# A change to a kernel

A Trainium2 kernel in raw Bass. Each change is traced through the code before it is run; then its result is given, and at the end why.

## The inputs

From the reference program:

~~~python
D_MODEL = 2048
BATCH = 1
SEQ = 512
DEPTH = 1
CHUNK = 64
SB_BLOCK = 128
N_MEM = 256
D_MIX = D_MODEL
N_GROUPS = 4
GROUP_WIDTH = D_MIX // N_GROUPS
N_GROUP_HEADS = 4
HEAD_DIM = GROUP_WIDTH // N_GROUP_HEADS
GLA_DK = HEAD_DIM // 2
GLA_LOWRANK = 16
GLA_NORMALIZER = 16.0
DN_CONV = 4
ROPE_THETA = 10000.0
N_CROSS_HEADS = 4
CROSS_HEAD_DIM = D_MODEL // N_CROSS_HEADS
D_FF = 4 * D_MODEL
NORM_EPS = 1e-6
RET_COLS = (GROUP_WIDTH, GROUP_WIDTH, GROUP_WIDTH, GROUP_WIDTH)
GLA_COLS = (N_GROUP_HEADS * GLA_DK, N_GROUP_HEADS * GLA_DK, GROUP_WIDTH, GROUP_WIDTH, GLA_LOWRANK)
SB_COLS = (GROUP_WIDTH, GROUP_WIDTH, GROUP_WIDTH)
DN_COLS = (3 * GROUP_WIDTH, GROUP_WIDTH, N_GROUP_HEADS, N_GROUP_HEADS)
IN_SPLITS = RET_COLS + GLA_COLS + SB_COLS + DN_COLS
D_IN = sum(IN_SPLITS)
kernel_name = "hybrid_parallel_group_streaming_encoder"
_drawn_inputs = setup_inputs
def setup_inputs(seed: int = 0) -> dict:
    key = jax.random.key(seed)
    ks = jax.random.split(key, 21)
    f32 = jnp.float32
    nrm = lambda k, shape, scale: jax.random.normal(k, shape, f32) * scale
    gain = lambda k, shape: 1.0 + 0.02 * jax.random.normal(k, shape, f32)
    offset = jax.random.randint(ks[2], (BATCH, 1), 0, 4096, dtype=jnp.int32)
    positions = offset + jnp.arange(SEQ, dtype=jnp.int32)[None, :]
    dt0 = jnp.exp(jax.random.uniform(ks[9], (DEPTH, N_GROUP_HEADS), f32,
                                     minval=math.log(1e-3), maxval=math.log(1e-1)))
    return {
        "x": jax.random.normal(ks[0], (BATCH, SEQ, D_MODEL), f32),
        "mem": jax.random.normal(ks[1], (BATCH, N_MEM, D_MODEL), f32),
        "positions": positions,
        "ln_mix": gain(ks[3], (DEPTH, D_MODEL)),
        "w_in": nrm(ks[4], (DEPTH, D_MODEL, D_IN), D_MODEL ** -0.5),
        "gla_w_up": nrm(ks[5], (DEPTH, GLA_LOWRANK, N_GROUP_HEADS * GLA_DK), GLA_LOWRANK ** -0.5),
        "gla_b_up": nrm(ks[6], (DEPTH, N_GROUP_HEADS * GLA_DK), 0.02),
        "dn_conv_w": nrm(ks[7], (DEPTH, DN_CONV, 3 * GROUP_WIDTH), DN_CONV ** -0.5),
        "dn_a_log": jnp.log(jax.random.uniform(ks[8], (DEPTH, N_GROUP_HEADS), f32, minval=1.0, maxval=16.0)),
        "dn_dt_bias": dt0 + jnp.log(-jnp.expm1(-dt0)),
        "mix_head_norm": gain(ks[10], (DEPTH, D_MIX)),
        "w_mix_out": nrm(ks[11], (DEPTH, D_MIX, D_MODEL), D_MIX ** -0.5),
        "ln_cross": gain(ks[12], (DEPTH, D_MODEL)),
        "ln_mem": gain(ks[13], (DEPTH, D_MODEL)),
        "w_cross_q": nrm(ks[14], (DEPTH, D_MODEL, D_MODEL), D_MODEL ** -0.5),
        "w_cross_kv": nrm(ks[15], (DEPTH, D_MODEL, 2 * D_MODEL), D_MODEL ** -0.5),
        "w_cross_o": nrm(ks[16], (DEPTH, D_MODEL, D_MODEL), D_MODEL ** -0.5),
        "ln_mlp": gain(ks[17], (DEPTH, D_MODEL)),
        "w_mlp_up": nrm(ks[18], (DEPTH, D_MODEL, D_FF), D_MODEL ** -0.5),
        "w_mlp_down": nrm(ks[19], (DEPTH, D_FF, D_MODEL), D_FF ** -0.5),
        "ln_final": gain(ks[20], (D_MODEL,)),
    }
def setup_inputs(seed=0):
    import zlib
    import numpy as np
    out = dict(_drawn_inputs(seed))
    spreads = {}
    factors = {'ln_mix': 2.877,
     'gla_b_up': 8.0,
     'mix_head_norm': 4.556,
     'ln_cross': 8.0,
     'ln_mem': 8.0,
     'ln_mlp': 10.645,
     'ln_final': 8.301}
    for name, (base, spread) in spreads.items():
        noise = np.random.default_rng([zlib.crc32(name.encode()), seed]).standard_normal(out[name].shape)
        drawn = base * np.exp(spread * noise) if base else spread * noise
        out[name] = __import__('jax').numpy.asarray(drawn.astype(out[name].dtype))
    for name, factor in factors.items():
        out[name] = (out[name] * factor).astype(out[name].dtype)
    return out
~~~

## The kernel

This version passes the check below. Parts that the changes do not touch are left out, as marked.

~~~python
import math
from contextlib import ExitStack
import concourse.bass as bass
from concourse import mybir
F32 = mybir.dt.float32
F32R = mybir.dt.float32r
I32 = mybir.dt.int32
ALU = mybir.AluOpType
ACT = mybir.ActivationFunctionType
AX = mybir.AxisListType
P = 128
EPS = 1e-6
HOP, SEG = "hop", "segment"
# ... lines 14 to 20 left out
    def at(self, d=0):
# ... lines 22 to 33 left out
class Chain:
    def __init__(self, eng, sem):
        self.eng, self.sem, self.count = eng, sem, Count()
    def put(self, ins):
        ins.then_inc(self.sem, 1)
        self.count.step()
    def sync(self):
        self.eng.wait_ge(self.sem, self.count.at())
    def link(self, ins):
        self.put(ins)
        self.sync()
# ... lines 45 to 50 left out
special_in vec_in small_in pos_in slab_hi slab_lo slab_mul slab_out consts heads_done x_in2 x_in3
# ... lines 52 to 54 left out
dn_inv dn_qk dn_dd dn_dt dn_masked dn_at dn_pair dn_tok dn_x dn_zero dn_ct dn_u dn_uev dn_v dn_uw dn_uwev dn_eg
# ... lines 56 to 62 left out
def build(nc, x_cols, mem_cols, positions, w_in, gla_w_up, dn_a_log, dn_dt_bias,
          w_mix_out, w_cross_q, w_cross_kv, w_cross_o, w_small, vec_cols, conv_cols,
          w_mlp_up, w_mlp_down, ln_final, inv_freq, out, park="Internal"):
    D, S = x_cols.shape
    NMEM = mem_cols.shape[1]
    KT, NT, MT = D // P, S // P, NMEM // P
# ... lines 69 to 97 left out
    C_BUP = CONV * 3 * NH
    C_N = C_BUP + 2
    KV0 = 1 + 4 * NH + 4 * NH + 6 * NH // 2 + 6 * NH // 2
# ... lines 101 to 106 stand in the diff
    w_cqt_v, w_co_v = (w[0].rearrange("(h d p) n -> p h d n", d=NH, p=P) for w in (w_cross_q, w_cross_o))
    w_dn_v = w_mlp_down[0].rearrange("(c j e p) n -> e p c j n", j=HM, e=2, p=P)
    def dram(name, shape):
# ... lines 110 to 115 left out
    with ExitStack() as ctx:
        def alloc(scope):
            return lambda name, shape, dt=F32: scope.enter_context(nc.sbuf_tensor(name, shape, dt))
        on = {name: ctx.enter_context(nc.semaphore(name)) for name in SEMS}
# ... lines 120 to 130 left out
        M = [ctx.enter_context(nc.psum_tensor(f"mix_ps{j}", [P, S], F32)) for j in range(6)]
# ... lines 132 to 140 left out
        sb = alloc(ctx)
# ... lines 142 to 145 left out
        with ExitStack() as scope:
            sb = alloc(scope)
            stage = sb("stage", [P, 2, 6, S])
            rows = sb("rows", [P, S])
# ... lines 150 to 159 left out
        sb = alloc(ctx)
# ... lines 161 to 164 left out
        sb = alloc(ctx)
# ... lines 166 to 178 left out
        sb = alloc(ctx)
# ... lines 180 to 182 left out
        ident = sb("ident", [P, P])
# ... lines 184 to 192 left out
        sb = alloc(mix)
        tri_round = sb("tri_round", [P, P], F32R)
        tri_incl = sb("tri_incl", [P, P])
# ... lines 196 to 201 stand in the diff
            sb("mixers_below", [P, 20 * S])
            oacc = sb("oacc", [P, S])
        sb = alloc(mix)
# ... lines 205 to 221 left out
        with ExitStack() as scope:
# ... lines 223 to 229 left out
            dn_lt = sb("dn_lt", [P, S])
            dn_at = sb("dn_at", [P, S])
            dn_ctt = sb("dn_ctt", [P, 2, S])
            dn_xx = sb("dn_xx", [P, S])
            dn_xt = sb("dn_xt", [P, S])
# ... lines 235 to 245 stand in the diff
            b_all = sb("b_all", [P, 2, S])
            gla_t = sb("gla_t", [P, 2, S])
            restart = sb("restart", [P, S])
# ... lines 249 to 281 left out
        sb = alloc(ctx)
# ... lines 283 to 314 left out
        FINAL_ORDER = [(2, 0), (3, 0), (2, 1), (3, 1), (0, 0), (1, 0), (0, 1), (1, 1)]
        SUM_AT = {T1: 0, T2: 2, T3: 4, T4: 6}
        def halves_of(t, n, which):
# ... lines 318 to 325 stand in the diff
        def score_ps(j):
            bank, at = SC[j]
# ... lines 328 to 330 left out
        def _(sp):
# ... lines 332 to 471 left out
        def _(pool):
            chain = Chain(pool, on["pool_chain"])
            pool.dma_start(convs[:], conv_cols).then_inc(on["vec_in"], 16)
            chain.put(nc.gpsimd.memset(ident[:], 0.0))
            chain.put(nc.gpsimd.memset(ones[:], 1.0))
            chain.put(nc.gpsimd.memset(eps_col[:], EPS))
            chain.sync()
            nc.gpsimd.affine_select(out=ident[:], in_=ident[:], compare_op=ALU.not_equal, fill=1.0, base=0,
                                    pattern=[[-1, P]], channel_multiplier=1).then_inc(on["consts"], 1)
# ... lines 481 to 488 left out
            def triangle(t, sign, base, op):
                chain.link(nc.gpsimd.memset(t.bitcast(F32), 1.0))
                chain.put(nc.gpsimd.affine_select(out=t, in_=t.bitcast(F32), compare_op=op, fill=0.0, base=base,
                                                  pattern=[[-sign, P]], channel_multiplier=sign))
            triangle(tri_round[:], 1, 0, ALU.is_ge)
            chain.put(nc.gpsimd.memset(ones_round[:].bitcast(F32), 1.0))
            triangle(tri_incl[:], -1, 0, ALU.is_ge)
            triangle(tri_strict[:], -1, 0, ALU.is_gt)
            for n, h in enumerate(LEVELS):
                nb = P // (2 * h)
                chain.link(nc.gpsimd.memset(lvl_mask[:, n], 0.0))
                upper = lvl_mask[:, n].rearrange("p (b two h) -> p b two h", two=2, h=h)[:, :, 1, :]
                chain.link(nc.gpsimd.memset(upper, 1.0))
                chain.link(nc.gpsimd.affine_select(out=upper, in_=upper, compare_op=ALU.is_ge, fill=0.0, base=0,
                                                   pattern=[[-2 * h, nb], [0, h]], channel_multiplier=1))
# ... lines 504 to 509 stand in the diff
            chain.link(nc.gpsimd.iota(dist[:], pattern=[[1, S]], base=0, channel_multiplier=-1,
                                      allow_small_or_imprecise_dtypes=True))
            nc.gpsimd.memset(pos_rowf[:], 0.0).then_inc(on["dist_ready"], 1)
            slabs, heads = Count(5), Count()
            def park_y(tile):
                pool.wait_ge(on["heads_done"], heads.at(2))
                slot = heads.first % 2
                pool.dma_start(y_park[bass.ds(tile, 1), :, :].rearrange("a p s -> p a s"),
                               ytile[:, slot:slot + 1, :]).then_inc(y_parked[slot], 16)
# ... lines 519 to 531 left out
            with pool.Fori(0, NH // 2) as i:
                slabs.enter(i, 8)
                heads.enter(i, 2)
# ... lines 535 to 553 stand in the diff
            slabs.leave(NH // 2)
            heads.leave(NH // 2)
            for par in range(2):
# ... lines 557 to 607 left out
            def sum_squares(park=False, squared=xsq):
                for k in range(KT):
# ... lines 610 to 615 left out
                    else:
                        pool.wait_ge(on["xacc_ready"], squares.at())
                        ins = nc.gpsimd.tensor_tensor(xacc[:], xacc[:], squared[:, k % 2], ALU.add)
# ... lines 619 to 630 left out
            def sum_hidden(p, buf):
# ... lines 632 to 636 left out
                nc.gpsimd.tensor_tensor(s4, a12, s2, ALU.subtract).then_inc(on["u_summed"], 1)
# ... lines 638 to 662 left out
            pool.dma_start(b12[:].rearrange("p j n -> p (j n)"),
                           ln_final.rearrange("(a d) -> a d", a=1).broadcast_to([P, D])).then_inc(on["vec_in"], 16)
# ... lines 665 to 673 left out
        def _(pe):
            slabs, act, act_out, heads, levels = Count(), Count(), Count(), Count(), Count()
            mm = nc.tensor.matmul
# ... lines 677 to 708 left out
            def turn(dst, src, done, n=NT):
                for t in range(n):
                    last = nc.tensor.transpose(dst[:, t * P:(t + 1) * P], src(t), ident[:])
# ... lines 712 to 714 left out
            def norm_sum():
                pe.wait_ge(on["sq_ready"], heads.at(1))
                mm(M[1][:], ones[:], sq[:], start=True, stop=True).then_inc(on["norm_sum"], 1)
            def scores(k, q, done):
                for j in range(NT):
                    last = mm(score_ps(j), k[:, j * P:(j + 1) * P], q[:, j * P:S], start=True, stop=True)
                last.then_inc(on[done], 1)
            def attend(weights):
                pe.wait_ge(on["vtok_ready"], heads.at(1))
                for j in range(NT):
                    last = mm(M[0][:, j * P:S], vtok[:, j], packed(weights, j), start=j == 0, stop=j == NT - 1)
                last.then_inc(on["o_ready"], 1)
            pe.wait_ge(on["consts"], 1)
            def opening_total():
                for _ in range(11):
                    yield HOP
                pe.wait_ge(on["o_add"], KT)
                mm(M[0][:], ones[:], oacc[:], start=True, stop=True).then_inc(on["opening_pe"], 1)
                yield SEG
            def tables():
                pe.wait_ge(on["opening_dve"], 1)
                pe.wait_ge(on["opening_act"], 1)
                mm(M[0][:], ones[0:1, :], pos_rowf[:], start=True, stop=True).then_inc(on["opening_pe"], 1)
# ... lines 738 to 740 left out
                for n, r in enumerate((BETA, DECAY)):
                    for t in range(NT):
                        last = nc.tensor.transpose(M[1 + n][:, t * NH:(t + 1) * NH], rows[r:r + NH, t * P:(t + 1) * P],
                                                   ident[r:r + NH, r:r + NH])
# ... lines 745 to 764 left out
            def delta_norms(hd):
                for n, t in enumerate((dn_gb, dn_dt)):
                    pe.wait_ge(on["dn_sq"], hd * 2 + (n + 1))
                    mm(M[n][:], ones[:], t[:], start=True, stop=True).then_inc(on["dn_l2"], 1)
# ... lines 769 to 774 left out
            def delta(par, hd):
# ... lines 776 to 780 left out
                for n, half in enumerate((slice(P // 2, P), slice(0, P // 2))):
                    last = mm(M[n][:], ones_round[half, :], dn_rows[half, :], start=True, stop=True)
# ... lines 783 to 787 left out
                for c in range(NT):
                    mm(tile(M[2], c), tile(k, c), tile(k, c), start=True, stop=True)
                    last = mm(tile(M[3], c), tile(k, c), tile(q, c), start=True, stop=True)
# ... lines 791 to 800 stand in the diff
                                  halves_of(tile(dn_xx, c), n, 0), start=True, stop=True)
                    last.then_inc(on["dn_u"], 1)
                    yield HOP
                    yield HOP
                    pe.wait_ge(on["dn_uev"], hd * 6 + n)
                    for c in range(NT):
                        if n == 5:
                            mm(halves_of(tile(M[3], c), n, 0), tile(dn_xt, c), halves_of(tile(dn_uu, c), n, 0), start=True,
                               stop=True)
                        rows = slice(0, P if n < 6 else P // 2)
# ... lines 811 to 819 stand in the diff
                    else:
                        yield HOP
                        yield HOP
                pe.wait_ge(on["dn_x"], hd * 7 + 7)
                pe.wait_ge(on["dn_bvk"], hd + 1)
                for c in range(NT):
                    mm(tile(M[2], c), tile(dn_xt, c), tile(dn_bv, c), start=True, stop=True)
                    last = mm(tile(M[3], c), tile(dn_kbe, c), tile(dn_xt, c), start=True, stop=True)
# ... lines 828 to 831 left out
                pe.wait_ge(on["dn_masked"], hd + 1)
                pe.wait_ge(on["dn_inv"], hd * 2 + 4)
                for c in range(NT):
                    if c:
                        pe.wait_ge(on["dn_state"], hd * 3 + c)
                        mm(M[4][:, 0:P], tile(dn_wt, c), dn_st[:], start=True, stop=True).then_inc(on["dn_ws"], 1)
                        mm(tile(M[0], c), dn_st[:], tile(dn_qg, c), start=True, stop=False)
                        yield HOP
                        pe.wait_ge(on["dn_vnew"], hd * 3 + c)
                    v_new = dn_vn[:] if c else tile(dn_uu, 0)
                    if c < NT - 1:
                        mm(M[5][:, 0:P], tile(dn_kdec, c), v_new, start=True, stop=True).then_inc(on["dn_ds"], 1)
                    last = mm(tile(M[0], c), v_new, tile(dn_at, c), start=c == 0, stop=True)
# ... lines 845 to 855 left out
            def gla_logits():
                pe.wait_ge(on["up_in"], 16)
                for p in range(2):
                    mm(M[p][:], gla_up[:, p * P:(p + 1) * P], rows[0:RANK, :], start=True, stop=True).then_inc(
                        on["gla_z"], 1)
            def gla(par):
# ... lines 862 to 869 left out
                for c in range(NT):
                    for hh in range(2):
                        last = mm(cut(M[2 + hh], c, c + 1), cut(half(k, hh), c, c + 1),
# ... lines 873 to 879 left out
                for n in range(9):
                    for _ in range((7 - 3 * par, 2)[n] if n < 2 else 3 if n % 2 else 5):
# ... lines 882 to 884 left out
                    ps = [M[4 + hh] if n % 2 == 0 else M[2 + hh] for hh in range(2)]
                    if n == 1:
                        pe.wait_ge(on["gla_lvout"], par * 8 + 1)
                    elif n in (2, 3):
                        pe.wait_ge(on["gla_topout"], par * 2 + n - 1)
                    elif n >= 4:
                        pe.wait_ge(on["gla_lvout"], par * 8 + n - 2)
                    for c in range(2 if n < 2 else NT):
                        for hh in range(2):
                            if n == 0:
                                last = mm(cut(ps[hh], 2 * c, 2 * c + 2), cut(half(qk, hh), c, c + 1),
                                          cut(half(qk, hh), 2, 4), start=True, stop=True)
                            elif n == 1:
                                last = mm(cut(ps[hh], c, c + 1), cut(half(qk, hh), 2 * c, 2 * c + 1),
# ... lines 899 to 929 left out
            def stick(par):
                for hh in range(2):
# ... lines 932 to 934 left out
                    if hd == 2:
                        pe.wait_ge(on["mem_add"], KT)
                        mm(M[1][:, 0:NMEM], ones[:], macc[:], start=True, stop=True).then_inc(on["mem_total"], 1)
# ... lines 938 to 1011 left out
            def total(n):
# ... lines 1013 to 1015 left out
                mm(M[5][:], ones[:], xacc[:], start=True, stop=True).then_inc(on["x_total"], 1)
# ... lines 1017 to 1174 left out
        def _(act):
# ... lines 1176 to 1178 left out
            RET_LINKS, DN_LINKS = 6, 13
            def split_hi():
# ... lines 1181 to 1185 left out
                fn(w_hi[:, slot], w_raw[:, slot], ACT.Copy).then_inc(on["slab_hi"], 1)
# ... lines 1187 to 1199 left out
            def values(bank):
                act.wait_ge(on["vt_ready"], heads.at(1))
                fn(vtok[:].rearrange("p t s -> p (t s)"), bank[:], ACT.Copy).then_inc(on["vtok_ready"], 1)
# ... lines 1203 to 1217 left out
            fn(small(w_hi), small(w_raw), ACT.Copy).then_inc(on["slab_hi"], 1)
            for q in range(4):
                act.wait_ge(x_in[q], 16)
                for k in range(4 * q, 4 * q + 4):
                    fn(act_hi[:, k], x_t[:, k], ACT.Copy, scale=vecs[:, V_MIX + k:V_MIX + k + 1]).then_inc(on["xg_hi"], 1)
                if q < 3:
                    square_x(q)
            def opening():
# ... lines 1226 to 1228 left out
                act.wait_ge(on["consts"], 1)
# ... lines 1230 to 1232 left out
            def tables():
                b, a = slice(BETA, BETA + NH), slice(DECAY, DECAY + NH)
# ... lines 1235 to 1237 left out
                chain.put(fn(sq[b], rows[b], ACT.Exp, scale=-1.0))
                chain.put(fn(cols[a, 22:23], cols[a, 20:21], ACT.Exp))
                chain.link(fn(gtmp[a], rows[a], ACT.Identity, bias=cols[a, 21:22]))
# ... lines 1241 to 1246 left out
                for h in range(NH):
                    last = fn(ret_dec[:, h], dist[:], ACT.Exp, scale=LOG_GAMMA[h])
                    if h < NH - 1:
                        chain.put(last)
# ... lines 1251 to 1253 left out
                chain.put(fn(sin_t[:], sin_t[:], ACT.Sin))
# ... lines 1255 to 1259 left out
                for n in range(2):
                    last = fn(rcols[:, :, n * NH:(n + 1) * NH], M[1 + n][:, 0:NT * NH].rearrange("p (t h) -> p t h", h=NH),
                              ACT.Copy)
                last.then_inc(on["opening_act"], 1)
                yield SEG
            def retention(par):
                head_starts()
                act.wait_ge(on["slab_out"], slabs.at(-1))
                for n in range(2):
                    chain.put(fn(ret_t[0:CH, n], stage[CH:P, par, n], ACT.Copy, scale=-1.0))
                    last = fn(ret_t[CH:P, n], stage[0:CH, par, n], ACT.Copy)
                    if n == 0:
                        chain.put(last)
# ... lines 1273 to 1300 left out
            def delta(hd):
                act.wait_ge(on["bcast_ps"], hd + 1)
                act.wait_ge(on["dn_qk"], hd + 1)
                fn(dn_gb[:], M[0][:], ACT.Copy).then_inc(on["dn_gbev"], 1)
# ... lines 1305 to 1307 left out
                chain.link(fn(dn_cols[:, 0:3].rearrange("p a t -> p (a t)"),
                              dn_cols[:, 4:7].rearrange("p a t -> p (a t)"), ACT.Exp))
                nc.scalar.copy(cols[:, 18:19], cols[:, 17:18]).then_inc(on["dn_colexp"], 1)
# ... lines 1311 to 1319 stand in the diff
                take_u(3)
                delta_silu(hd + 1, 0, dn_temp[0])
                take_u(4)
# ... lines 1323 to 1329 left out
                chain.put(fn(dn_uu[:], M[2][:], ACT.Copy))
                chain.sync()
                fn(dn_wt[:], M[3][:], ACT.Copy).then_inc(on["dn_uwev"], 1)
# ... lines 1333 to 1344 left out
            def gla(par):
# ... lines 1346 to 1354 left out
                for n in range(9):
# ... lines 1356 to 1359 left out
                    if n < 2:
                        act.wait_ge(on["gla_lv"], par * 9 + n + 1)
                        for hh in range(2):
                            bank, o = M[4 - 2 * n + hh], gla_o[:, hh]
                            if n == 0:
                                last = fn(o[:, P:5 * P], bank[:], ACT.Copy)
                            else:
                                chain.put(fn(o[:, 0:P], bank[:, 0:P], ACT.Copy))
                                last = fn(o[:, 5 * P:6 * P], bank[:, P:2 * P], ACT.Copy)
                            if hh == 0:
                                chain.put(last)
# ... lines 1371 to 1381 left out
            def stick(par):
                for hh in range(2):
# ... lines 1384 to 1391 left out
                    for at, n, bank in parts:
                        last = fn(sb_x[:, at:at + n], bank[:, 0:n], ACT.Copy, scale=QSCALE)
                        if at < OFF[2]:
                            chain.put(last)
# ... lines 1396 to 1404 left out
                    fn(sb_hi[:], sb_m[:], ACT.Copy).then_inc(on["sb_hi"], 1)
# ... lines 1406 to 1466 left out
            for k in range(KT):
                wait_free(k)
                fn(act_hi[:, k, 0:NMEM], mem_back[:, k], ACT.Copy, scale=vecs[:, V_MEM + k:V_MEM + k + 1]).then_inc(
# ... lines 1470 to 1478 left out
            def activations(gain=None, free=wait_free):
                for k in range(KT):
# ... lines 1481 to 1483 left out
                    fn(act_hi[:, k], main[:, k], ACT.Copy, **scale).then_inc(on["xg_hi"], 1)
# ... lines 1485 to 1491 left out
            def key_hi(p):
                act.wait_ge(kv_loaded[p], 16)
                fn(k_hi[p][:], k_raw[p][:], ACT.Copy).then_inc(on["key_hi"], 1)
# ... lines 1495 to 1508 left out
            def scores_hi(j, hh):
# ... lines 1510 to 1512 left out
                fn(product_part(vo_hi, j, hh), quads(down_ps[3 * (1 - slabs.first % 2)][:]), ACT.Copy).then_inc(
# ... lines 1514 to 1542 left out
            def value_hi(k):
                free_scored(k)
                fn(act_hi[:, k, 0:NMEM], v_raw[:, k], ACT.Copy).then_inc(on["xg_hi"], 1)
            def values_hi(h):
                slabs.step()
                act.wait_ge(on["slab_mul"], slabs.at())
                fn(vo_hi[:, MT * h:MT * (h + 1)], down_ps[3 * (1 - slabs.first % 2)][:], ACT.Copy).then_inc(on["vo_hi"], 1)
                split_hi()
            def turned_hi(i, src):
                fn(pt_part(act_hi, i), halves(src), ACT.Copy).then_inc(on["pt_hi"], 1)
# ... lines 1553 to 1588 left out
            def hidden_hi(c, j):
# ... lines 1590 to 1592 left out
                fn(u_hi[:], ucomb[:, j % 2, 1:], ACT.Copy).then_inc(on["u_hi_done"], 1)
            def up_chunk(c, first=False, last=False):
                for w in range(MC):
# ... lines 1596 to 1600 left out
                    if first and 2 <= w <= NT + 1:
                        for g in (0, 2):
                            act.wait_ge(on["main_turned"], 4 * (w - 2) + g + 1)
                            fn(main[:, 4 * g:4 * g + 4, (w - 2) * P:(w - 1) * P],
                               M[2 + g][:].rearrange("p (k d) -> p k d", d=P), ACT.Copy).then_inc(on["main_even"], 1)
# ... lines 1606 to 1615 left out
            def half_hi(c, h):
# ... lines 1617 to 1620 left out
                elif q == B11:
# ... lines 1622 to 1625 left out
                fn(half_w[0][h % 4][:], source[q][:, 2 * half:2 * half + 2], ACT.Copy).then_inc(on["slab_hi"], 1)
# ... lines 1627 to 1650 left out
            def final_rstd(a, done):
                act.wait_ge(on["fin_squared"], squares.n)
                for t in (a, a + 1):
                    chain.put(fn(fcols[:, 4, t:t + 1], fcols[:, 2, t:t + 1], ACT.Ln, scale=1.0 / D,
# ... lines 1655 to 1686 left out
        @block.vector
        def _(dve):
            chain = Chain(dve, on["dve_chain"])
# ... lines 1690 to 1696 stand in the diff
                dve.wait_ge(on["slab_hi"], slabs.at(2))
                tt(w_lo[:, slot], w_raw[:, slot], f32(w_hi[:, slot]), ALU.subtract).then_inc(on["slab_lo"], 1)
            def evict_scaled(dst):
# ... lines 1700 to 1734 left out
            tt(small(w_lo), small(w_raw), f32(small(w_hi)), ALU.subtract).then_inc(on["slab_lo"], 1)
            dve.wait_ge(on["special_in"], 32)
            for k in range(KT):
                dve.wait_ge(on["xg_hi"], k + 1)
                stt(out=act_lo[:, k], in0=x_t[:, k], scalar=vecs[:, V_MIX + k:V_MIX + k + 1], in1=f32(act_hi[:, k]),
                    op0=ALU.mult, op1=ALU.subtract).then_inc(on["act_ready"], 1)
# ... lines 1741 to 1750 left out
            def tables():
                b, a = slice(BETA, BETA + NH), slice(DECAY, DECAY + NH)
                yield HOP
                chain.link(ts(rows[b], rows[b], -80.0, None, ALU.max))
# ... lines 1755 to 1769 left out
                chain.put(v.reciprocal(rows[b], sq[b]))
                chain.put(v.memset(nrm[a], 1.0))
                chain.sync()
                chain.put(v.memset(nrm[a, 0::P], 0.0))
                chain.link(stt(out=gtmp[a], in0=gtmp[a], scalar=0.0, in1=sq[a], op0=ALU.max, op1=ALU.add))
                chain.link(ts(gtmp[a], gtmp[a], cols[a, 22:23], -1.0, ALU.mult, ALU.mult))
                v.tensor_tensor_scan(rows[a], nrm[a], gtmp[a], 0.0, ALU.mult, ALU.add).then_inc(on["opening_dve"], 1)
# ... lines 1777 to 1785 left out
            def retention(par, hd):
# ... lines 1787 to 1790 left out
                for n, t in enumerate((q, k)):
                    dst = (ret_q, ret_k)[n]
                    chain.put(tt(dst[:], t, cos_t[:], ALU.mult))
                    chain.link(tt(ret_t[:, n], ret_t[:, n], sin_t[:], ALU.mult))
                chain.put(tt(ret_q[:], ret_q[:], ret_t[:, 0], ALU.add))
# ... lines 1796 to 1829 left out
            def delta_rows(hd):
                of_head = lambda r: ident[r:r + NH, bass.ds(hd + r, 1)]
                for r in (DECAY, BETA):
                    chain.put(ts(dn_rows[r:r + NH], rows[r:r + NH], of_head(r), None, ALU.mult))
                chain.sync()
                for r, rest in ((DECAY, 3 * P // 4), (BETA, 0)):
                    last = stt(out=dn_rows[rest:rest + NH], in0=rows[r:r + NH], scalar=of_head(r),
                               in1=f32(dn_rows[r:r + NH]), op0=ALU.mult, op1=ALU.subtract)
                last.then_inc(on["bcast_rows"], 1)
            def delta_first():
                yield HOP
                chain.link(v.memset(dn_rows[:].bitcast(F32), 0.0))
                delta_rows(0)
                for t in range(2):
                    delta_conv(0, 0, t)
                delta_silu(0, (0, 1))
                yield SEG
# ... lines 1847 to 1851 left out
            def delta(par, hd):
                gcol = rcols[:, :, bass.ds(hd + NH, 1)]
                beta = rcols[:, :, bass.ds(hd, 1)]
                col = lambda n: dn_cols[:, n].unsqueeze(2)
                wide = lambda c: c.broadcast_to([P, NT, P])
# ... lines 1857 to 1859 left out
                chain.put(tt(flat3(dn_bs[:]), flat3(M[1][:]), every_tile(tri_strict[:]), ALU.mult))
                dve.wait_ge(on["dn_gbev"], hd + 1)
                chain.link(tt(flat3(dn_dt[:]), flat3(dn_gb[:]), wide(gcol), ALU.subtract))
                ts(dn_dt[:], dn_dt[:], 0.0, None, ALU.min).then_inc(on["dn_dd"], 1)
                g_last = dn_gb[:, P - 1::P].unsqueeze(2)
                v.tensor_copy(col(4), gcol)
                tt(col(5), g_last, gcol, ALU.subtract)
                v.tensor_copy(col(6), g_last).then_inc(on["dn_cols"], 1)
                dve.wait_ge(on["vt_ready"], heads.at(1))
                tt(flat3(dn_bv[:]), flat3(M[4][:]), wide(beta), ALU.mult).then_inc(on["vtok_ready"], 1)
# ... lines 1870 to 1872 left out
                tt(dn_lt[:], M[2][:], dn_bs[:], ALU.mult).then_inc(on["dn_pair"], 1)
                tt(dn_at[:], M[3][:], dn_dt[:], ALU.mult).then_inc(on["dn_at"], 1)
                dve.wait_ge(on["dn_colexp"], hd + 1)
                chain.link(tt(col(7), col(0), beta, ALU.mult))
# ... lines 1877 to 1887 stand in the diff
                    if n == 5:
                        xx = halves_of(dn_xx[:], n, 0)
# ... lines 1890 to 1911 stand in the diff
                delta_conv(1 - par, hd + 1, 2)
                take_v(6)
# ... lines 1914 to 1916 left out
                for c in range(NT):
                    if c:
                        dve.wait_ge(on["dn_ws"], hd * 3 + c)
                        tt(dn_vn[:], dn_uu[:, c * P:(c + 1) * P], M[4][:, 0:P], ALU.subtract).then_inc(on["dn_vnew"], 1)
# ... lines 1921 to 1934 left out
            def gla_logits():
                chain.link(v.memset(restart[:], 1.0))
                chain.put(v.memset(restart[:, 0::CH], 0.0))
                for p in range(2):
                    dve.wait_ge(on["gla_l"], p + 1)
                    chain.link(stt(out=gla_t[:, p], in0=gla_t[:, p], scalar=0.0, in1=gla_e[:, p], op0=ALU.min,
                                   op1=ALU.subtract))
                    chain.put(v.tensor_tensor_scan(b_loc[:, p], restart[:], gla_t[:, p], 0.0, ALU.mult, ALU.add))
                    chain.put(v.tensor_tensor_scan(b_all[:, p], gla_t[:, p], restart[:], 0.0, ALU.add, ALU.min))
                chain.sync()
            def gla(par):
# ... lines 1946 to 1949 left out
                def distances(n):
# ... lines 1951 to 1953 left out
                    mid = lo[:, :, h - 1:h].broadcast_to([P, S // (2 * h), h])
                    chain.put(tt(e_up, up, mid, ALU.subtract))
                    tt(e_lo, mid, lo, ALU.subtract).then_inc(on["gla_d"], 1)
                def decayed(n):
# ... lines 1958 to 1963 left out
                    chain.put(tt(d_up, halves(gla_qs[:], h)[1], e_up, ALU.mult))
                    tt(d_lo, halves(k, h)[0], e_lo, ALU.mult).then_inc(on["gla_qe"], 1)
                    dve.wait_ge(on["gla_qe"], par * 9 + n + 1)
                def take(n):
                    dve.wait_ge(on["gla_lv"], par * 9 + n + 1)
                    mask = every_tile(lvl_mask[:, n - 2].bitcast(mybir.dt.uint32))
                    for hh in range(2):
                        bank = M[4 + hh] if n % 2 == 0 else M[2 + hh]
                        ins = v.copy_predicated(flat3(gla_s[:, hh]), mask, flat3(bank[:]))
                        if hh == 0:
                            chain.put(ins)
# ... lines 1975 to 1982 left out
                for n in range(9):
                    if n != 1:
                        decayed(n)
                    if n == 0:
                        decayed(1)
                        dve.wait_ge(on["gla_diag"], par + 1)
                        for hh in range(2):
                            ins = tt(flat3(gla_s[:, hh]), flat3(M[2 + hh][:]), every_tile(ident[:]), ALU.mult)
# ... lines 1991 to 2012 left out
            def stick(par):
                for hh in range(2):
# ... lines 2015 to 2025 left out
                    tt(sb_m[:], sb_m[:], sb_l[:], ALU.subtract).then_inc(on["sb_keep"], 1)
                    dve.wait_ge(on["sb_hi"], hd + 1)
                    tt(sb_lo[:], sb_m[:], f32(sb_hi[:]), ALU.subtract).then_inc(on["sb_lk"], 1)
# ... lines 2029 to 2041 left out
            tt(rows[0:SMALL], G[0][0:SMALL], rstd[0:SMALL], ALU.mult).then_inc(on["slab_out"], 1)
# ... lines 2043 to 2094 left out
            for k in range(KT):
                dve.wait_ge(on["mem_hi"], k + 1)
                stt(out=act_lo[:, k, 0:NMEM], in0=mem_back[:, k], scalar=vecs[:, V_MEM + k:V_MEM + k + 1],
                    in1=f32(act_hi[:, k, 0:NMEM]), op0=ALU.mult, op1=ALU.subtract).then_inc(
# ... lines 2099 to 2160 left out
            def key_lo(p):
                dve.wait_ge(on["key_hi"], p + 1)
                tt(k_lo[:], k_raw[p][:], f32(k_hi[p][:]), ALU.subtract).then_inc(on["key_lo"], 1)
            def scores_lo(n, j, hh):
# ... lines 2165 to 2167 left out
                tt(product_part(vo_lo, j, hh), quads(down_ps[3 * (1 - slabs.first % 2)][:]),
                   f32(product_part(vo_hi, j, hh)), ALU.subtract).then_inc(on["slab_out"], 1)
            def head_max(p, n):
# ... lines 2171 to 2175 left out
                stt(out=ccols[:, 1, both], in0=ccols[:, 0, both], scalar=-1.0,
                    in1=crs[:, 1, both].unsqueeze(2).broadcast_to([P, 2, 2]), op0=ALU.mult, op1=ALU.mult).then_inc(
# ... lines 2178 to 2208 left out
            def value_lo(k):
                splits.step()
                dve.wait_ge(on["xg_hi"], KT + splits.n)
                tt(act_lo[:, k, 0:NMEM], v_raw[:, k], f32(act_hi[:, k, 0:NMEM]), ALU.subtract).then_inc(on["act_ready"], 1)
            def values_lo(n):
# ... lines 2214 to 2218 left out
                tt(vo_lo[:, pair], down_ps[3 * (1 - slabs.first % 2)][:], f32(vo_hi[:, pair]), ALU.subtract).then_inc(
                    on["slab_out"], 1)
                split_lo()
            def turned_lo(i, src):
                dve.wait_ge(on["pt_hi"], i + 1)
                tt(pt_part(act_lo, i), halves(src), f32(pt_part(act_hi, i)), ALU.subtract).then_inc(on["pt_ready"], 1)
# ... lines 2225 to 2253 left out
            def hidden_lo(c, j):
# ... lines 2255 to 2257 left out
                tt(u_lo[:], ucomb[:, j % 2, 1:], f32(u_hi[:]), ALU.subtract).then_inc(on["u_lo_done"], 1)
# ... lines 2259 to 2285 left out
            def half_lo(c, h):
                q, half = h % 14 // 2, h % 2
                dve.wait_ge(on["slab_hi"], c * 28 + (SLABS + h + 1))
                tt(half_w[1][h % 4][:], source[q][:, 2 * half:2 * half + 2], f32(half_w[0][h % 4][:]),
                   ALU.subtract).then_inc(on["slab_lo"], 1)
            def first_sum(c, n, half):
# ... lines 2292 to 2297 left out
                tt(t1[:, cut], b12[:, cut], b11[:, cut], ALU.subtract).then_inc(on["half_sums"], 1)
            def second_sum(c, n, half):
# ... lines 2300 to 2303 left out
                tt(t24[:, cut], b22[:, cut], t1[:, cut], ALU.subtract).then_inc(on["half_sums"], 1)
            def third_sum(c, n, half):
                cut = slice(2 * half, 2 * half + 2)
                dve.wait_ge(on["slab_lo"], c * 28 + (14 * n + SLABS - 14 + 11 + half))
                tt(t3[:, cut], b22[:, cut], b12[:, cut], ALU.subtract).then_inc(on["half_sums"], 1)
            def fourth_sum(c, n, half):
# ... lines 2310 to 2313 left out
                tt(t24[:, cut], b21[:, cut], t24[:, cut], ALU.subtract).then_inc(on["half_sums"], 1)
# ... lines 2315 to 2431 left out
~~~

## The check

Each version is built for the chip and then run in the instruction-level simulator with its race detector on. The run must end, and the outputs must be finite and agree with the reference within bounds. A version can fail by a data race, a semaphore race, a deadlock, NaN or inf, wrong values, a read of memory that it has not written, or a refusal by the build. The simulator fills memory that was never written with NaN and refuses most reads of bytes that still belong to an earlier tile. The race detector takes semaphore waits and drains, with what follows from them, as order. Queue order serves between TensorE's matmuls and transposes, except in the row-tile case below; on another engine it does not order a compute instruction's write after an earlier compute instruction's read, whatever the distance. It also counts as data races, when nothing orders them, two engines on one PSUM bank and 32-partition quadrant, reads included; two matmuls from different row tiles of one tiling mode into one bank and quadrant; and two Pool instructions in which different Q7 cores both read or both write the same 16 partitions, the cores being counted from each operand's start partition. A wait on an engine's compute instruction covers its earlier compute instructions. Most reads of SBUF or PSUM bytes last written under another tensor's name are refused, padding included.

## Change 1, to the kernel above

~~~diff
--- before.py
+++ after.py
@@ -101,6 +101,7 @@
     OUT0 = KV0 + 2 * KT
     KV_SIDE = 12
     BETA, DECAY = 32, 64
+    BK, NB = 32, P // 32
     SMALL = DECAY + NH
     kview = lambda w: w[0].rearrange("(k p) n -> p k n", p=P)
     w_in_v, w_out_v, w_ckv_v, w_up_v = map(kview, (w_in, w_mix_out, w_cross_kv, w_mlp_up))
@@ -196,6 +197,9 @@
         tri_strict = sb("tri_strict", [P, P])
         ones_round = sb("ones_round", [P, P], F32R)
         lvl_mask = sb("lvl_mask", [P, 7, P])
+        blk_mask = sb("blk_mask", [P, 5, BK])
+        blk_ident = sb("blk_ident", [P, BK])
+        blk_u = sb("blk_u", [P, 4, NT, BK])
         with ExitStack() as scope:
             sb = alloc(scope)
             osq = sb("osq", [P, 4, S])
@@ -235,11 +239,15 @@
             dn_uu = sb("dn_uu", [P, S])
             dn_bv = sb("dn_bv", [P, S])
             dn_kdec = sb("dn_kdec", [P, S])
+            blk_l = sb("blk_l", [P, NT, BK])
+            blk_x = sb("blk_x", [P, NT, BK])
+            blk_xt = sb("blk_xt", [P, NT, BK])
             dn_st = sb("dn_st", [P, P])
             dn_vn = sb("dn_vn", [P, P])
             dn_cols = sb("dn_cols", [P, 8, NT])
         dn_temp = (dn_gb, dn_dt, dn_bs)
         dn_kbe, dn_wt, dn_qg = dn_s[:, 0], dn_s[:, 1], dn_s[:, 2]
+        blk_c = dn_wt.rearrange("p (n c s) -> p n c s", n=4, s=BK)
         with ExitStack() as scope:
             sb = alloc(scope)
             b_loc = sb("b_loc", [P, 2, S])
@@ -318,8 +326,13 @@
             return t.rearrange("p (b two h) -> p b two h", two=2, h=2 ** n)[:, :, which, :]
         past_first = lambda c, inside: not isinstance(c, int) or c > 0 or inside
         flat3 = lambda t: t.rearrange("p (t s) -> p t s", s=P)
+        flat = lambda t: t[:].rearrange("p c s -> p (c s)")
         per_tile = lambda c: c.unsqueeze(2).broadcast_to([P, NT, P])
         every_tile = lambda m: m.unsqueeze(1).broadcast_to([P, NT, P])
+        def block_rows(g):
+            return slice(g * BK, (g + 1) * BK)
+        def diagonal(t, g):
+            return flat3(t[block_rows(g)])[:, :, block_rows(g)]
         def packed(t, j):
             return t[:, OFF[j]:OFF[j] + WID[j]]
         SC = [(3, 0), (4, 0), (5, 0), (5, WID[2])]
@@ -504,6 +517,12 @@
                 chain.put(nc.gpsimd.affine_select(out=upper, in_=upper, compare_op=ALU.is_ge, fill=0.0, base=h - 1,
                                                   pattern=[[2 * h, nb], [0, h]], channel_multiplier=-1))
             chain.sync()
+            for g in range(NB):
+                for n in range(5):
+                    chain.put(nc.gpsimd.tensor_copy(blk_mask[block_rows(g), n], lvl_mask[block_rows(g), 6 - n, block_rows(g)]))
+                chain.put(nc.gpsimd.tensor_copy(blk_ident[block_rows(g)], ident[block_rows(g), block_rows(g)]))
+            chain.put(nc.gpsimd.memset(blk_u[:], 0.0))
+            chain.sync()
             nc.gpsimd.memset(cols[0:1, 31:32], 0.0).then_inc(on["consts"], 1)
             pool.dma_start(pos_row[:], positions).then_inc(on["pos_in"], 16)
             pool.dma_start(freq_col[:], inv_freq).then_inc(on["pos_in"], 16)
@@ -535,19 +554,14 @@
                 for par in range(2):
                     hd = i * 2 + par
                     pool.wait_ge(on["dn_pair"], hd + 1)
-                    for n in range(7):
-                        if n == 2:
-                            pool.wait_ge(on["dn_at"], hd + 1)
-                            nc.gpsimd.tensor_tensor(flat3(dn_at[:]), flat3(dn_at[:]), every_tile(tri_incl[:]),
-                                                    ALU.mult).then_inc(on["dn_masked"], 1)
-                            pool.wait_ge(on["dn_x"], hd * 7 + 1)
-                        if n >= 3:
-                            pool.wait_ge(on["dn_v"], hd * 6 + (n - 2))
-                        lvl = lvl_mask[:, 6 - n]
-                        nc.gpsimd.tensor_tensor(flat3(dn_ctt[:, n % 2]), flat3(dn_lt[:]), every_tile(lvl),
+                    for n in (5, 6):
+                        nc.gpsimd.tensor_tensor(flat3(dn_ctt[:, n % 2]), flat3(dn_lt[:]), every_tile(lvl_mask[:, 6 - n]),
                                                 ALU.mult).then_inc(on["dn_ct"], 1)
-                        if n == 0 or n >= 3:
-                            nc.gpsimd.memset(dn_uu[:], 0.0).then_inc(on["dn_zero"], 1)
+                    for t in (dn_xt, dn_xx, dn_uu):
+                        nc.gpsimd.memset(t[:], 0.0).then_inc(on["dn_zero"], 1)
+                    pool.wait_ge(on["dn_at"], hd + 1)
+                    nc.gpsimd.tensor_tensor(flat3(dn_at[:]), flat3(dn_at[:]), every_tile(tri_incl[:]),
+                                            ALU.mult).then_inc(on["dn_masked"], 1)
                     make_gate(stage[:, par, 3])
                     park_y(i * 2 + (Y_DN + par))
                     slabs.step(4)
@@ -791,10 +805,33 @@
                 last.then_inc(on["dn_gram"], 1)
                 yield HOP
                 turn(M[5], lambda t: tile(k, t), "dn_tok")
-                for _ in range(7):
+                for _ in range(6):
                     yield HOP
-                for n in range(1, 7):
-                    pe.wait_ge(on["dn_ct"], hd * 7 + (n + 1))
+                for n in range(1, 5):
+                    pe.wait_ge(on["dn_x"], hd * 7 + n)
+                    yield HOP
+                    for c in range(NT):
+                        for g in range(NB):
+                            r = block_rows(g)
+                            last = mm(halves_of(M[2][r, c * BK:(c + 1) * BK], n, 0), blk_c[r, n - 1, c],
+                                      halves_of(blk_x[r, c], n, 0), start=True, stop=True)
+                    last.then_inc(on["dn_u"], 1)
+                    yield HOP
+                    pe.wait_ge(on["dn_uev"], hd * 6 + n)
+                    yield HOP
+                    for c in range(NT):
+                        for g in range(NB):
+                            r = block_rows(g)
+                            last = mm(halves_of(M[4][r, c * BK:(c + 1) * BK], n, 1), blk_u[r, n - 1, c],
+                                      halves_of(blk_xt[r, c], n, 1), start=True, stop=True)
+                    last.then_inc(on["dn_v"], 1)
+                    if n in (1, 4):
+                        yield SEG
+                    else:
+                        for _ in range(4 - n):
+                            yield HOP
+                for n in range(5, 7):
+                    pe.wait_ge(on["dn_ct"], hd * 2 + (n - 4))
                     pe.wait_ge(on["dn_x"], hd * 7 + n)
                     for c in range(NT):
                         last = mm(halves_of(tile(M[2], c), n, 0), tile(dn_ctt[:, n % 2], c),
@@ -811,9 +848,7 @@
                         last = mm(halves_of(tile(M[4], c), n, 1)[rows], tile(dn_uu, c)[:, rows],
                                   halves_of(tile(dn_xt, c), n, 1), start=True, stop=True)
                     last.then_inc(on["dn_v"], 1)
-                    if n in (1, 4):
-                        yield SEG
-                    elif n == 5:
+                    if n == 5:
                         yield HOP
                         delta_norms(hd + 1)
                         yield HOP
@@ -1311,9 +1346,11 @@
                 fn(dn_gb[:], dn_gb[:], ACT.Exp).then_inc(on["dn_eg"], 1)
                 def take_u(n):
                     act.wait_ge(on["dn_u"], hd * 6 + n)
-                    if n < 6:
-                        act.wait_ge(on["dn_zero"], hd * 5 + n)
-                    fn(halves_of(dn_uu[:], n, 0), halves_of(M[2][:], n, 0), ACT.Copy).then_inc(on["dn_uev"], 1)
+                    if n == 5:
+                        act.wait_ge(on["dn_zero"], hd * 3 + 3)
+                    u = blk_u[:, n - 1].rearrange("p c s -> p (c s)") if n < 5 else dn_uu[:]
+                    ps = M[2][:, 0:NT * BK] if n < 5 else M[2][:]
+                    fn(halves_of(u, n, 0), halves_of(ps, n, 0), ACT.Copy).then_inc(on["dn_uev"], 1)
                 take_u(1)
                 yield SEG
                 take_u(2)
@@ -1690,7 +1727,7 @@
             slabs, heads, parked = Count(), Count(), Count()
             v = nc.vector
             tt, ts, stt = v.tensor_tensor, v.tensor_scalar, v.scalar_tensor_tensor
-            RET_LINKS, DN_LINKS = 6, 25
+            RET_LINKS, DN_LINKS = 6, 36
             f32 = lambda t: t.bitcast(F32)
             def split_lo():
                 slot = (slabs.first + 1) % 2
@@ -1877,11 +1914,34 @@
                 dve.wait_ge(on["dn_tok"], hd + 1)
                 tt(flat3(dn_kbe), flat3(M[5][:]), wide(col(7)), ALU.mult)
                 tt(flat3(dn_kdec[:]), flat3(M[5][:]), wide(col(1)), ALU.mult).then_inc(on["dn_bvk"], 1)
-                dve.wait_ge(on["dn_ct"], hd * 7 + 1)
-                chain.link(tt(flat3(dn_xt[:]), every_tile(ident[:]), flat3(dn_ctt[:, 0]), ALU.subtract))
-                v.transpose(dn_xx[:], dn_xt[:]).then_inc(on["dn_x"], 1)
+                for g in range(NB):
+                    chain.put(v.tensor_copy(blk_l[block_rows(g)], diagonal(dn_lt, g)))
+                chain.sync()
+                over = lambda m: m.unsqueeze(1).broadcast_to([P, NT, BK])
+                chain.link(tt(blk_x[:], blk_l[:], over(blk_mask[:, 0]), ALU.mult))
+                chain.link(tt(blk_xt[:], over(blk_ident[:]), blk_x[:], ALU.subtract))
+                for n in range(4):
+                    tt(blk_c[:, n], blk_l[:], over(blk_mask[:, n + 1]), ALU.mult)
+                v.transpose(flat(blk_x), flat(blk_xt)).then_inc(on["dn_x"], 1)
                 dve.wait_ge(on["dn_eg"], hd + 1)
                 tt(dn_qg, dn_c[:, 0], dn_gb[:], ALU.mult).then_inc(on["dn_qg"], 1)
+                def take_block_v(n):
+                    dve.wait_ge(on["dn_x"], hd * 7 + n)
+                    dve.wait_ge(on["dn_v"], hd * 6 + n)
+                    xt = halves_of(flat(blk_xt), n, 1)
+                    chain.link(tt(xt, xt, halves_of(M[4][:, 0:NT * BK], n, 1), ALU.subtract))
+                    if n < 4:
+                        v.transpose(flat(blk_x), flat(blk_xt)).then_inc(on["dn_x"], 1)
+                        return
+                    dve.wait_ge(on["dn_zero"], hd * 3 + 2)
+                    for g in range(NB - 1):
+                        chain.put(v.transpose(diagonal(dn_xx, g), blk_xt[block_rows(g)]))
+                    for g in range(NB):
+                        last = v.tensor_copy(diagonal(dn_xt, g), blk_xt[block_rows(g)])
+                        if g < NB - 1:
+                            chain.put(last)
+                    chain.sync()
+                    last.then_inc(on["dn_x"], 1)
                 def take_v(n):
                     dve.wait_ge(on["dn_x"], hd * 7 + n)
                     dve.wait_ge(on["dn_v"], hd * 6 + n)
@@ -1890,22 +1950,18 @@
                         chain.put(tt(xx, xx, halves_of(M[3][:], n, 0), ALU.subtract))
                     rows = slice(0, P if n < 6 else P // 2)
                     xt = halves_of(dn_xt[:], n, 1)[rows]
-                    last = tt(xt, xt, halves_of(M[4][:], n, 1)[rows], ALU.subtract)
-                    if n < 5:
-                        chain.link(last)
-                        last = v.transpose(dn_xx[:], dn_xt[:])
-                    last.then_inc(on["dn_x"], 1)
-                yield SEG
-                take_v(1)
+                    tt(xt, xt, halves_of(M[4][:], n, 1)[rows], ALU.subtract).then_inc(on["dn_x"], 1)
+                yield SEG
+                take_block_v(1)
                 yield HOP
                 delta_rows(hd + 1)
                 dve.wait_ge(on["dn_at"], hd + 1)
                 dve.wait_ge(on["dn_qg"], hd + 1)
                 for t in range(2):
-                    take_v(t + 2)
+                    take_block_v(t + 2)
                     delta_conv(1 - par, hd + 1, t)
                 yield SEG
-                take_v(4)
+                take_block_v(4)
                 delta_silu(hd + 1, (0, 1))
                 yield HOP
                 take_v(5)
~~~

### Trace

1. Hunks in order.
- Constants `BK, NB = 32, 4`.
- New SBUF `blk_mask` [128,5,32], `blk_ident` [128,32], `blk_u` [128,4,4,32].
- New `blk_l`, `blk_x`, `blk_xt` [128,4,32]; `blk_c` is a view of `dn_wt`.
- Helpers `flat`, `block_rows`, `diagonal`.
- Pool setup: 24 copies into `blk_mask` and `blk_ident`, memset of `blk_u`.
- Pool head loop: `dn_ct` twice, `dn_zero` three times, then `dn_masked`; waits on `dn_x` and `dn_v` removed.
- TensorE: levels 1 to 4 become 16 matmuls each into M[2] and M[4], on 32-partition slices.
- TensorE: yields of level 5 and 6 trimmed.
- ScalarE `take_u`: writes `blk_u` for n < 5; `dn_zero` wait only at n == 5.
- VectorE `DN_LINKS` 25 to 36.
- VectorE: block setup and `take_block_v`.
- VectorE: `take_v` loses its transpose; calls for 1 to 4 replaced.

2. TensorE level loop, n = 1, c = 0. `mm(halves_of(M[2][r, c * BK:(c + 1) * BK], n, 0), blk_c[r, n - 1, c], halves_of(blk_x[r, c], n, 0), ...)`. For g = 0..3 the operands and the output start at partitions 0, 32, 64, 96, so the tiles are (0,0), (32,32), (64,64), (96,96). The Trainium skill, "TensorE: Matmul & The Clock Gate", allows start partitions 0/32/64/96 when the tile position matches the operands; it matches. Are different row tiles writing one bank and quadrant? Row tile g writes only quadrant g of M[2]. The Trainium skill, "PSUM — Partial Sum Buffer", places the collision at bank × quadrant, and the check counts it so. The four g are in four quadrants, and the four c of one g share a row tile. The same holds for M[4]. The later 128-row matmuls of level 5 belong to another tiling mode and follow `dn_x` waits. Each matmul has `start=True, stop=True`, so no accumulation group is left open.

3. VectorE chain count. Old head: 25. Removed: 1 link in the setup and 4 links in `take_v` for n = 1..4, giving 20. Added: 4 copies into `blk_l`, 2 links, 4 links in `take_block_v`, 3 transposes, 3 copies: 16. The total 36 equals the new `DN_LINKS`.

4. End of `take_block_v(4)`. Per g = 0..2 a transpose is put on the chain, then copies g = 0..2 are put, then `chain.sync()` is emitted, and afterwards `last.then_inc(on["dn_x"], 1)` is attached to the copy for g = 3, which stands before the wait. That copy carries one increment only. A wait on an engine's compute instruction covers its earlier compute instructions, so `dn_x` at hd·7+5 covers the three transposes and four copies. `dn_x` per head: 1 (setup), 3 (n = 1..3), 1 (n = 4), 2 (`take_v` 5, 6) = 7, matching `hd * 7`.

5. Only three diagonal blocks of `dn_xx` are transposed. Is block 3 needed? Level 5 reads `halves_of(tile(dn_xx, c), 5, 0)`: h = 32, columns 0–31 and 64–95. Level 6 reads columns 0–63. Blocks 0, 1, 2 are used; columns 96–127 never. The rest is zero from the Pool memset, waited by `dn_zero` ≥ hd·3+2 (memsets in order `dn_xt`, `dn_xx`, `dn_uu`). For hd = 1: 5, the `dn_xx` memset of head 1. Correct count.

6. Pool memsets against the previous head. `dn_xt`, `dn_xx`, `dn_uu`, `dn_ctt` are now overwritten right after `pool.wait_ge(on["dn_pair"], hd + 1)`. `dn_pair` comes from the VectorE read of M[2], produced by the gram matmuls of head hd, which follow on TensorE all reads of head hd−1 (`dn_xt`, `dn_uu`, `dn_ctt`). The VectorE reads of `dn_uu` and updates of `dn_xt` in head hd−1 precede the `dn_pair` instruction on the same engine, so the wait covers them. The ScalarE write of `dn_uu` is released by `dn_uwev`, whose waiters are among the lines left out. The `dn_gram` wait on VectorE is likewise left out.

7. Semaphore values. `dn_ct`: two per head; TensorE waits hd·2+1 at n = 5 and hd·2+2 at n = 6; slots 1 and 0 match `n % 2`. `dn_zero`: three per head; ScalarE waits hd·3+3 at n = 5. `dn_u`, `dn_uev`, `dn_v` stay six per head. Pool no longer waits on anything later than `dn_at`, so no cycle forms through it.

8. `blk_c` in `dn_wt`. VectorE writes four slices with no increment; the following transpose increments `dn_x`, which TensorE waits on at n = 1, covering them. Input `blk_l` is ordered by `chain.sync()` after its four copies. Is the previous head's TensorE read of `dn_wt` finished? It precedes this head's gram matmuls, whose result VectorE consumed for `dn_lt`. ScalarE rewrites `dn_wt` from M[3] only after the matmuls behind `dn_x` ≥ hd·7+7. The view keeps the tensor's name.

9. VectorE same-engine hazards. The copies read `dn_lt`, written by the `dn_pair` instruction; `chain.link(tt(col(7), ...))` lies between and its wait covers earlier instructions. `blk_x` is written as scratch, linked, read into `blk_xt`, linked, then overwritten by the transpose. In `take_block_v(n)`, the wait `dn_x` ≥ hd·7+n covers the transpose that read `blk_xt`; `dn_v` ≥ hd·6+n covers the TensorE reads of `blk_xt` and `blk_x`. For the next head, `blk_xt` and `blk_l` are rewritten after several chain syncs.

10. PSUM banks. M[2]: read by VectorE for `dn_lt` before the first `dn_x`; at level n ScalarE reads after `dn_u`, and level n+1 writes follow TensorE's own `dn_uev` wait. M[4]: read for `dn_bv` before the first `dn_x`; level n+1 writes follow `dn_x` ≥ hd·7+n+1, after the subtract. Columns read are the halves written: at n = 4, h = 16, columns 0–15 of each 32. None unwritten.

11. `blk_u`. Each level has its own slice, only half 0 is ever written, half 1 keeps the setup zero. The lhsT is [32,32]; the result equals the diagonal block of the old product because levels up to h = 16 stay within 32-blocks. ScalarE's overwrite in the next head follows `dn_u`, after the earlier TensorE reads. The memset is ordered through `dist_ready`, which a later Pool memset increments; the waits on `dist_ready` are among the lines left out. `blk_u` is allocated beside `lvl_mask`, outside the aliased scope.

12. Pool setup copies. These 24 copies have no wait between them. Counting cores from each operand's start partition, every 32-partition instruction uses cores 0 and 1. Instructions with the same g touch the same partitions with the same cores; different g touch different partitions. The `blk_u` memset over 128 partitions uses another tensor, and the earlier 128-partition writes of `lvl_mask` are behind `chain.sync()`. No pair has different cores on one 16-partition group. In the head loop all operands start at partition 0.

13. Space and schedule. Growth is 640 + 128 + 2048 bytes, plus 1536 in the scoped region; the total cannot be formed. TensorE keeps two SEG yields (n = 1, 4); the interleaver is left out, so the HOP changes cannot be tested.

14. Weighing. No printed line gives a fault. The riskiest new accesses are the four row tiles writing M[2] and M[4], closed by the output slice `M[2][r, ...]` keeping each in its own quadrant, and the early Pool memsets, closed by the `dn_pair` wait. Residual risk lies in the build's acceptance of the tile at partition 96, space and the unseen interleaving. A pass is expected.

Verdict before the run: it passes the check (chance of passing: 62 in 100).

### Result

The version failed with a data race.

~~~text
RaceCondition: Serialization hazard (Pool instruction with Q7 core 0 writing SBUF partitions 32-47 then Pool instruction with Q7 core 2 writing SBUF partitions 32-47): the earlier instruction is Pool instruction #62 and engine Pool is only synchronized with Pool instructions through #50 when the current instruction issues; two Q7 cores both reading, or both writing, the same 16 SBUF partitions at the same time can corrupt data and hang the Pool engine (seen on trn2 hardware). Make the Pool engine wait for the earlier instruction's completion before it issues the current one.
Earlier instruction:
I-849 :  PL TensorCopy out=[dt.float32@blk_ident_set+1024:[[32, 32], [1, 32]]] in=[dt.float32@ident_set+4128:[[128, 32], [1, 32]]]  update:S[pool_chain]++1
Current instruction:
I-862 :  PL Memset out=[dt.float32@blk_u_set:[[512, 128], [1, 512]]] mode=Const constant=0  update:S[pool_chain]++1
~~~

## Trying a fix

The message pairs two Pool writes to partitions 32-47. The earlier, #62 (I-849), is the `blk_ident` copy for g = 1: offset 1024 is 32 rows of 32 elements, so its output starts at partition 32, which core 0 serves. The later, I-862, is the added `memset(blk_u[:], 0.0)`: it starts at partition 0, so core 2 serves 32-47. The tensors differ, but the hazard goes by partitions; step 12 dismissed it for that reason. #62 is the twelfth of 24 copies, so #50 precedes the first copy: the last wait is the `chain.sync()` before the loop. The copies agree among themselves, and a sync follows the memset. The repair can supply a wait between copies and memset; there one `chain.sync()` covers every copy with g > 0.

~~~diff
--- before.py
+++ after.py
@@ -522,4 +522,5 @@
                     chain.put(nc.gpsimd.tensor_copy(blk_mask[block_rows(g), n], lvl_mask[block_rows(g), 6 - n, block_rows(g)]))
                 chain.put(nc.gpsimd.tensor_copy(blk_ident[block_rows(g)], ident[block_rows(g), block_rows(g)]))
+            chain.sync()
             chain.put(nc.gpsimd.memset(blk_u[:], 0.0))
             chain.sync()
~~~

All 24 copies are counted by `pool_chain` before the memset issues, so its cores 2 to 7 no longer meet cores 0 and 1 on the same partitions. `chain.sync()` adds a wait and no increment, so no count or space total moves. The remaining risk is a second fault hidden until now: the block transposes through `diagonal`, the early zeroing of `dn_xt` and `dn_xx`, or the left-out interleaving. The printed waits order these, so a pass is likelier than not. Chance of passing: 77 in 100.

The patched version passed the check.

The run confirms the cause and the one-line repair; the patched version was not run on a chip. The added `chain.sync()` cures the fault. It gives up any overlap of the `blk_u` memset with the copies, those for g = 0 included, which use the same cores. "The printed waits order these" is false of the left-out interleaving: no printed wait shows it, and step 6 lists waits that are left out.

## Why change 1 failed

The deciding rule is the check's: unordered Pool instructions race when different Q7 cores write the same 16 partitions, whatever the tensor. By it the copies for g = 2 and 3 clash as well. Before the change the printed setup writes here started at partition 0, so their cores agreed. On a chip corruption or a hang is possible; the Trainium skill, "GPSIMD Engine Reference", says consecutive Pool instructions are no barrier between cores.

The trace in hindsight. Step 12 had the count in hand, that every 32-partition copy uses cores 0 and 1, and did not apply it to the memset. It set the memset aside because it "uses another tensor", although the check words the rule by partitions alone. So its "No pair has different cores on one 16-partition group" is false, and with it step 14's "No printed line gives a fault". The trace named no second fault, and the patched version's run showed none. The counts of steps 3 and 4 hold on recount: 20 + 16 = 36 links and 7 `dn_x` per head. Step 1 misreads one hunk, without bearing on the fault: "yields of level 5 and 6 trimmed" is false. The diff leaves those yields as they were; it shortens `for _ in range(7)` before the levels to `range(6)` and regroups the yields of levels 1 to 4. Step 7's "Pool no longer waits on anything later than `dn_at`" is too wide: the same loop body then calls the printed `park_y`, which waits on `heads_done`, as it did before the change. Step 10's "columns 0–15 of each 32" holds for M[2] alone; in M[4] the half written and read is columns 16–31. Neither slip bears on the fault.

To carry over. When a change adds a Pool compute instruction and the operands of it and of its unsynchronized Pool neighbours do not all start at the same partition, map cores to partitions for each of them, whatever tensor it touches. Require a completion wait or an explicit drain wherever two different cores both write, or both read, the same 16 partitions.
